# A change to a kernel

A Trainium2 kernel in raw Bass. Each change is traced through the code before it is run; then its result is given, and at the end why.

## The inputs

From the reference program:

~~~python
D_MODEL = 1024
BATCH = 1
SEQ = 1024
DEPTH = 2
DEC_BATCH = 8
DEC_SEQ = 8
PAST_LEN = 256
PAGE_SIZE = 128
N_HEADS_A = 8
HEAD_DIM = 64
WIDTH_A = N_HEADS_A * HEAD_DIM
N_GROUPS_B = 8
GROUP_DIM = 64
WIDTH_B = N_GROUPS_B * GROUP_DIM
CHUNK = 128
Q_BLOCK = 128
EPS = 1e-6
IN_COLS = 4 * WIDTH_A + N_HEADS_A + 3 * WIDTH_B + 2 * D_MODEL
kernel_name = "fox_gmlp_gated_hybrid_step"
_drawn_inputs = setup_inputs
def setup_inputs(seed: int = 0) -> dict:
    key = jax.random.key(seed)
    ks = jax.random.split(key, 20)
    n_pages = PAST_LEN // PAGE_SIZE
    n_used = DEC_BATCH * n_pages
    n_pool = n_used + n_used // 4
    f32 = jnp.float32
    nrm = lambda k, shape, s: jax.random.normal(k, shape, f32) * s
    page_table = jax.random.permutation(ks[0], n_pool)[:n_used].reshape(DEC_BATCH, n_pages).astype(jnp.int32)
    return {
        "x_prompt": nrm(ks[1], (BATCH, SEQ, D_MODEL), 1.0),
        "x_sample": nrm(ks[2], (DEC_BATCH, DEC_SEQ, D_MODEL), 1.0),
        "cache_k": nrm(ks[3], (DEPTH, n_pool, PAGE_SIZE, N_HEADS_A, HEAD_DIM), 1.0),
        "cache_v": nrm(ks[4], (DEPTH, n_pool, PAGE_SIZE, N_HEADS_A, HEAD_DIM), 1.0),
        "cache_logf": jax.nn.log_sigmoid(3.0 + nrm(ks[5], (DEPTH, n_pool, PAGE_SIZE, N_HEADS_A), 1.0)),
        "page_table": page_table,
        "norm_g": 1.0 + nrm(ks[6], (DEPTH, D_MODEL), 0.05),
        "w_in": nrm(ks[7], (DEPTH, D_MODEL, IN_COLS), D_MODEL ** -0.5),
        "b_forget": 3.0 + nrm(ks[8], (DEPTH, N_HEADS_A), 0.5),
        "q_norm_g": 1.0 + nrm(ks[9], (DEPTH, HEAD_DIM), 0.05),
        "k_norm_g": 1.0 + nrm(ks[10], (DEPTH, HEAD_DIM), 0.05),
        "v_norm_g": 1.0 + nrm(ks[11], (DEPTH, WIDTH_B), 0.05),
        "w_s": nrm(ks[12], (DEPTH, N_GROUPS_B, CHUNK, CHUNK), CHUNK ** -0.5),
        "b_s": 1.0 + nrm(ks[13], (DEPTH, N_GROUPS_B, CHUNK), 0.1),
        "w_proj_a": nrm(ks[14], (DEPTH, WIDTH_A, D_MODEL), WIDTH_A ** -0.5),
        "w_proj_b": nrm(ks[15], (DEPTH, WIDTH_B, D_MODEL), WIDTH_B ** -0.5),
        "w_out": nrm(ks[16], (DEPTH, D_MODEL, D_MODEL), D_MODEL ** -0.5),
    }
def setup_inputs(seed=0):
    import zlib
    import numpy as np
    out = dict(_drawn_inputs(seed))
    spreads = {}
    factors = {'cache_logf': 3.064, 'q_norm_g': 8.0}
    for name, (base, spread) in spreads.items():
        noise = np.random.default_rng([zlib.crc32(name.encode()), seed]).standard_normal(out[name].shape)
        drawn = base * np.exp(spread * noise) if base else spread * noise
        out[name] = __import__('jax').numpy.asarray(drawn.astype(out[name].dtype))
    for name, factor in factors.items():
        out[name] = (out[name] * factor).astype(out[name].dtype)
    return out
~~~

## The kernel

This version passes the check below. Parts that the changes do not touch are left out, as marked.

~~~python
import concourse.bass as bass
from concourse import mybir
from contextlib import ExitStack
F32 = mybir.dt.float32
F32R = mybir.dt.float32r
I32 = mybir.dt.int32
ALU = mybir.AluOpType
ACT = mybir.ActivationFunctionType
AX = mybir.AxisListType
P = 128
D = 1024
KT = D // P
SEQ, DEPTH, DB, DT, PAST = 1024, 2, 8, 8, 256
NS_TOK = DB * DT
NTOK = SEQ + NS_TOK
H, HD = 8, 64
WA = H * HD
PAIRS = H // 2
NT = SEQ // P + 1
# ... lines 20 to 22 left out
N_POOL, NPG = 20, PAST // P
EPS = 1e-6
C_Q, C_K, C_V, C_GA = 0, WA, 2 * WA, 3 * WA
C_F = 4 * WA
C_U = C_F + H
C_VB, C_GB = C_U + WA, C_U + 2 * WA
C_MA = C_U + 3 * WA
C_MB = C_MA + D
IN_COLS = C_MB + D
NEG = -float(2.0 ** 100)
GC = 0.044715
# ... lines 34 to 39 stand in the diff
    def __call__(self, name, shape, dt=F32):
        n = 4
        for s in shape[1:]:
            n *= s
        t = self.nc.alloc_sbuf_tensor_at(f"{self.tag}_{name}", shape, dt, offset=self.at)
        self.at += (n + 31) // 32 * 32
        return t
# ... lines 47 to 51 left out
        last = nc.tensor.matmul(out, sl, mh, start=False, stop=stop and i == n - 1)
# ... lines 53 to 55 left out
def shared_weights(nc, g):
    A = Region(nc, "aw", g.at_w)
    g.a_whi, g.a_wlo = A("whi", [P, KT, WID], F32R), A("wlo", [P, KT, WID], F32R)
# ... lines 59 to 63 left out
    M = Region(nc, "mw", g.me_at)
    g.m_whi, g.m_wlo = M("whi", [P, 6, 512], F32R), M("wlo", [P, 6, 512], F32R)
    g.o_w = Region(nc, "ow", g.b_at - 4 * 4096)("w", [P, 2 * KT, 2, 512], F32R)
# ... lines 67 to 69 left out
def first_tile(nc, g, t, out, ks):
    r = slice(t * P, (t + 1) * P)
    for k in ks:
        last = three(nc, out[:, 0:WID], [(g.h_hi[:, k, r], g.h_lo[:, k, r], g.a_whi[:, k, :], g.a_wlo[:, k, :])],
                     k == 0, k == KT - 1)
    return last
def all_through(eng, g):
    eng.wait_ge(g.pe_through, g.phases)
    eng.wait_ge(g.act_through, g.phases)
# ... lines 79 to 84 stand in the diff
                 src[:, 0:3 * WA].rearrange("p (s n) -> p s n", s=3)[:, :, p * P:(p + 1) * P]).then_inc(done, 16)
    sp.dma_start(out[:, 3 * P:WID], src[:, C_F:C_F + H]).then_inc(done, 16)
def x_rows(g, t):
    return row(g.xp2, t) if t < PT_ else g.xs2[:, :]
def rows_phase(nc, g, norm_g):
    R = Region(nc, "in", g.b_at)
    S = g.sem("i", 0)
    z_first = g.sem("a", 0)("z")
    NX, NR = 4, 4
# ... lines 94 to 105 left out
    made, gains_in, consts, w_hi, w_lo = S("made"), S("gains"), S("consts"), S("whi"), S("wlo")
# ... lines 107 to 157 left out
    def _(pool):
# ... lines 159 to 162 left out
        nc.gpsimd.affine_select(out=g.ident[:, :], in_=g.ident[:, :], compare_op=ALU.not_equal, fill=1.0,
                                base=0, pattern=[[-1, P]], channel_multiplier=1).then_inc(made, 1)
        nc.gpsimd.affine_select(out=mask[:, :], in_=mask[:, :], compare_op=ALU.is_ge, fill=NEG,
                                base=0, pattern=[[-1, P]], channel_multiplier=1).then_inc(made, 1)
# ... lines 167 to 232 left out
def output_phase(nc, l, g):
    R = Region(nc, "wo", g.free_rows + 2880)
    S = g.sem("w", l)
    FIRST, NX, NW, NST = 4, 4, 16, 4
# ... lines 237 to 242 left out
    R.at = g.b_at - 4 * 4096 + NW * 4096
    sqj = R("sqj", [P, D])
    ss, ms, rs, ex = R("ss", [P, 2]), R("ms", [P, 2]), R("rs", [P, 2]), R("ex", [P, 1])
    stage, stage_a = R("stage", [P, NST, 512]), R("stagea", [P, 4, WID])
    assert R.at <= g.end, (R.tag, R.at, g.end)
    a_whi, a_wlo = g.a_whi, g.a_wlo
# ... lines 249 to 254 left out
    aw_in, aw_hi, aw_lo = [S(f"aw{i}") for i in range(4)], S("awhi"), S("awlo")
    m_hi, m_lo, y_ps, y_ready = S("mhi"), S("mlo"), S("yps"), S("yready")
    ss_r, ms_r, rs_r, hn_r, tr_r, h_hi, h_lo, own = (S("ss"), S("ms"), S("rs"), S("hn"), S("tr"), S("hhi"),
                                                    S("hlo"), S("own"))
    normed = l + 1 < DEPTH
    z_first = g.sem("a", l + 1)("z") if normed else None
# ... lines 261 to 270 left out
    def _(sp):
        def load(t):
            if t >= NX:
                sp.wait_ge(y_out[t % NX], 16 * (t // NX))
                if normed:
# ... lines 276 to 278 left out
        for u in range(PRE_OUT, NW):
# ... lines 280 to 283 left out
                         .rearrange("a p n -> (a p) n")).then_inc(w_in[slot(u)], 16)
            if u == 7 and normed:
# ... lines 286 to 300 stand in the diff
    @block.scalar
    def _(act):
        def split_w(u):
            if u >= PRE_OUT:
                act.wait_ge(w_in[slot(u)], 16 * ((u - PRE_OUT) // NST + 1))
                nc.scalar.activation(whi[:, u, :], stage[:, slot(u), :], ACT.Copy).then_inc(w_hi, 1)
        def evac(t):
            act.wait_ge(tr_r, t + 1)
            for b in range(2):
                nc.scalar.activation(g.h_hi[:, 4 * b:4 * b + 4, t * P:t * P + ROWS[t]],
                                     hps[b][:, :].rearrange("p (k r) -> p k r", k=4)[:, :, 0:ROWS[t]],
                                     ACT.Copy).then_inc(h_hi, 1)
# ... lines 313 to 315 left out
        for t in range(FIRST, NT):
            r = slice(t * P, t * P + ROWS[t])
            nc.scalar.activation(g.h_hi[:, :, r], g.m[:, :, r], ACT.Copy, scale=0.5).then_inc(m_hi, 1)
        if not normed:
            return
        for t in range(NT):
            act.wait_ge(y_ready, t + 1)
            if t:
                act.wait_ge(ss_r, t)
                if t >= 2:
# ... lines 326 to 336 stand in the diff
    def _(pool):
        all_through(pool, g)
        g.sem.clear(pool)
        nc.gpsimd.memset(ex[:, :], -0.5).then_inc(own, 1)
        pool.wait_ge(own, 1)
        for u in range(PRE_OUT, NW, 2):
            pool.wait_ge(w_hi, u - PRE_OUT + 1)
            nc.gpsimd.tensor_tensor(wlo[:, u, :], stage[:, slot(u), :], whi[:, u, :].bitcast(F32),
                                    ALU.subtract).then_inc(w_lo_p, 1)
        if not normed:
            return
        for t in range(NT):
            pool.wait_ge(ms_r, t + 1)
            if t >= 2:
# ... lines 351 to 360 stand in the diff
        def split_w(u):
            if u >= PRE_OUT:
                dve.wait_ge(w_hi, u - PRE_OUT + 1)
                nc.vector.tensor_tensor(wlo[:, u, :], stage[:, slot(u), :], whi[:, u, :].bitcast(F32),
                                        ALU.subtract).then_inc(w_lo_v, 1)
        def evac(t):
            for b in range(2):
                r = slice(t * P, t * P + ROWS[t])
                dve.wait_ge(h_hi, 2 * t + b + 1)
                nc.vector.tensor_tensor(g.h_lo[:, 4 * b:4 * b + 4, r],
                                        hps[b][:, :].rearrange("p (k r) -> p k r", k=4)[:, :, 0:ROWS[t]],
                                        g.h_hi[:, 4 * b:4 * b + 4, r].bitcast(F32),
                                        ALU.subtract).then_inc(h_lo, 1)
# ... lines 374 to 376 left out
        for t in range(FIRST, NT):
            r = slice(t * P, t * P + ROWS[t])
            dve.wait_ge(m_hi, t - FIRST + 1)
            nc.vector.scalar_tensor_tensor(g.h_lo[:, :, r], g.m[:, :, r], 0.5, g.h_hi[:, :, r].bitcast(F32),
                                           ALU.mult, ALU.subtract).then_inc(m_lo, 1)
# ... lines 382 to 409 left out
    def _(pe):
# ... lines 411 to 419 left out
        def unit(t, half, k, out):
            r = slice(t * P, t * P + ROWS[t])
            u = half * KT + k
            return three(nc, out[0:ROWS[t], :], [(g.h_hi[:, k, r], g.h_lo[:, k, r], whi[:, u, :], wlo[:, u, :])],
                         k == 0, k == KT - 1)
        g.sem.cleared(pe)
        for k in range(KT):
            if k < PRE_OUT:
                pe.wait_ge(*g.out_units[k])
            wait_split(pe, k)
            pe.wait_ge(g.head_lo, k + 1)
            for t in range(FIRST):
                unit(t, 0, k, yps0[t])
        for t in range(NT):
            if t >= FIRST:
                pe.wait_ge(m_lo, t - FIRST + 1)
                pe.wait_ge(y_ready, t - FIRST + 1)
# ... lines 437 to 447 left out
        if normed:
            pe.wait_ge(aw_lo, KT)
# ... lines 450 to 457 left out
NHEAD = 3
FB = 2 * KT
NF = 4
class Filler:
# ... lines 462 to 464 left out
        self.at = 0
        self.split = 0
        self.open = False
# ... lines 468 to 473 left out
    def read(self, left):
        while len(self.unread) > left:
            f = self.unread.pop(0)
            self.plan.append(("E", f))
            self.unsaved.append(f)
# ... lines 479 to 481 left out
    def half(self):
        if self.at == len(self.pieces):
            return
        b, c, half = self.pieces[self.at]
        if half == 0:
            self.read(1)
        self.plan.append(("P", b, c, half))
        self.at += 1
        self.open = half == 0
        if half:
            self.spill(0)
            self.unread.append(3 * b + c)
            if c == 2:
                self.weights(2 * b + 2 + NF)
    def chunk(self):
        self.half()
        self.half()
    def before_z(self):
        if self.open:
            self.half()
        self.read(0)
    def end(self):
        while self.at < len(self.pieces):
            self.half()
        self.read(0)
        self.spill(0)
def attention_plan():
    plan = []
    fill = Filler(plan)
    for t in range(NT):
# ... lines 512 to 514 left out
        if t >= 3:
            fill.weights(min(t - 2, NF))
    plan += [("F",)]
# ... lines 518 to 529 stand in the diff
    plan += [("S", 0, 2)]
    fill.half()
    fill.read(0)
    plan += [("S", 0, 3)]
    fill.half()
    fill.half()
    after = {}
# ... lines 537 to 546 left out
        at = [3, 5, 7, 9, 11, 13, 15, 17, 19]
# ... lines 548 to 582 left out
def attention_phase(nc, l, g):
    plan = attention_plan()
    R = Region(nc, "at", g.free_attention)
    S = g.sem("a", l)
    NW, NST, NTH = KT, 4, 3
# ... lines 588 to 590 left out
    R.at = g.at_w + 2 * KT * WID * 4
# ... lines 592 to 596 left out
    qk, k_lo = R("qk", [P, NHEAD, 2, SEQ], F32R), R("klo", [P, NHEAD, SEQ], F32R)
# ... lines 598 to 613 left out
    ones = prob[0:H, SEQ:2 * SEQ]
    order, chunk_at, nchunk = {}, {}, 0
    count = {}
    for s in plan:
        order[s] = count.get(s[0], 0)
        count[s[0]] = order[s] + 1
# ... lines 620 to 668 left out
        first, last = sorted(((2 * p) % NHEAD, (2 * p + 1) % NHEAD))
# ... lines 670 to 755 left out
        last = count["Z"]
# ... lines 757 to 873 left out
    def _(pool):
        own = [0]
        def link(ins):
            own[0] += 1
            ins.then_inc(pool_own, 1)
            pool.wait_ge(pool_own, own[0])
# ... lines 880 to 922 left out
    normed = set()
# ... lines 924 to 934 left out
    def _(dve):
        own = [0]
        def link(ins):
            own[0] += 1
            ins.then_inc(dve_own, 1)
            dve.wait_ge(dve_own, own[0])
# ... lines 941 to 1167 left out
def spatial_phase(nc, l, g):
    R = Region(nc, "sg", g.b_at)
    S = g.sem("s", l)
    NST = 3
    stage = R("stage", [P, NST, 512])
    assert R.at == g.b_at + 6144
# ... lines 1174 to 1176 left out
    vh, vl = R("vh", [P, 2, WA], F32R), R("vl", [P, 2, WA], F32R)
    ws = R("ws", [P, H, P])
    w_hi_s, w_lo_s = R("wshi", [P, H, P], F32R), R("wslo", [P, H, P], F32R)
    g2, gvb = R("g2", [P, WA]), R("gvb", [P, WA])
    sqv, thv = R("sqv", [P, WA]), R("thv", [P, WA])
    vs = R("vs", [64, WA])
    bs = R("bs", [P, PAIRS, P])
    wb, wbT = R("wb", [64, H, 64]), R("wbT", [64, H, 64])
    ss, ms, rs, ex = (R(x, [P, 1]) for x in ("ss", "ms", "rs", "ex"))
    assert R.at <= g.end - 4480, (R.at, g.end)
# ... lines 1187 to 1192 stand in the diff
    pt_in, l_in = S("pt"), S("lp")
    cst, cst2, ws_in, wb_z, ws_m, ws_ps, ws_hi, ws_lo, wb_ps, wb_r = (S(x) for x in (
        "cst", "cst2", "ws", "wbz", "wsm", "wsps", "wshi", "wslo", "wbps", "wbr"))
    z_ready, sq_r, w3_r, th_r, g2_r, ss_r, ms_r, rs_r, vb_r, vh_r, vl_r, g_ps, g_r, out = (S(x) for x in (
        "z", "sq", "w3", "th", "g2", "ss", "ms", "rs", "vb", "vh", "vl", "gps", "gr", "out"))
    g.unit_lo, g.gate_free, g.first_free = w_lo, g2_r, g_r
    block = g.block
    @block.sync
    def _(sp):
        all_through(sp, g)
        sp.dma_start(ws[:, :, :], g.w_s[bass.ds(l, 1), :, :, :].rearrange("a g t s -> t (a g) s")).then_inc(ws_in, 16)
        sp.dma_start(gvb[:, :], g.v_norm_g[bass.ds(l, 1), :].to_broadcast([P, WA])).then_inc(cst, 16)
        for p in range(PAIRS):
            for hh in range(2):
                sp.dma_start(bs[HD * hh:HD * hh + HD, p, :],
                             g.b_s[bass.ds(l, 1), 2 * p + hh, :].to_broadcast([HD, P])).then_inc(cst, 16)
        sp.dma_start(g.pages[:, :], g.page_table[:, :]).then_inc(pt_in, 16)
        sp.wait_ge(wb_z, 1)
        for b in range(DB):
            sp.dma_start(wb[DT * b:DT * b + DT, :, DT * b:DT * b + DT],
                         g.w_s[bass.ds(l, 1), :, 0:DT, 0:DT].rearrange("a g t s -> t (a g) s")).then_inc(cst2, 16)
        for u in range(PRE_BRANCH):
            if u >= NST:
                sp.wait_ge(w_lo, u - NST + 1)
# ... lines 1217 to 1219 left out
        for b in range(DB):
            for i in range(NPG):
                at = sp.value_load(g.pages[0:1, NPG * b + i:NPG * b + i + 1], min_val=0, max_val=N_POOL - 1)
                sp.dma_start(g.lp[:, i, b * H:(b + 1) * H],
                             g.cache_logf[bass.ds(l, 1), bass.ds(at, 1), :, :]
                             .rearrange("a c p n -> (a c p) n")).then_inc(l_in, 16)
        for t in range(NT):
# ... lines 1227 to 1229 left out
            sp.wait_ge(g_r, t + 1)
# ... lines 1231 to 1233 left out
        sp.wait_ge(l_in, 16 * DB * NPG)
        sp.sem_inc(g.sp_through, 1)
    @block.scalar
    def _(act):
# ... lines 1238 to 1240 left out
        for t in range(NT):
            n = ROWS[t]
            if t == 1:
                for i in range(2):
                    act.wait_ge(ws_ps, i + 1)
                    nc.scalar.activation(w_hi_s[:, 4 * i:4 * i + 4, :],
                                         wps[i][:, :].rearrange("p (g t) -> p g t", g=4), ACT.Copy).then_inc(ws_hi, 1)
                act.wait_ge(wb_ps, 1)
                nc.scalar.activation(wbT[:, :, :], gps[0][0:64, :].rearrange("p (g t) -> p g t", g=H),
                                     ACT.Copy).then_inc(wb_r, 1)
            z = zps[t % 2][0:n, :]
            act.wait_ge(z_ready, t + 1)
            if t:
                act.wait_ge(w3_r, t)
                act.wait_ge(g2_r, t)
# ... lines 1256 to 1259 left out
            act.wait_ge(g2_r, t + 1)
# ... lines 1261 to 1264 left out
            if t < PT_:
# ... lines 1266 to 1268 left out
                nc.scalar.activation(vh[:, t % 2, :], g2[:, :], ACT.Copy).then_inc(vh_r, 1)
            if 2 <= t < 2 + PRE_BRANCH:
                u = t - 2
                act.wait_ge(w_in[u % NST], 16 * (u // NST + 1))
                nc.scalar.activation(b_whi[:, u, :], stage[:, u % NST, :], ACT.Copy).then_inc(w_hi, 1)
        act.drain().then_inc(g.act_through, 1)
    @block.gpsimd
    def _(pool):
        n_ = [0]
        linked = S("pown")
        def link(ins):
# ... lines 1280 to 1285 stand in the diff
        link(nc.gpsimd.memset(ex[:, :], -0.5))
        pool.wait_ge(ws_in, 16)
        link(nc.gpsimd.affine_select(out=ws[:, :, :], in_=ws[:, :, :], compare_op=ALU.is_ge, fill=0.0, base=0,
                                     pattern=[[0, H], [-1, P]], channel_multiplier=1))
        pool.wait_ge(cst2, 16 * DB)
        link(nc.gpsimd.affine_select(out=wb[:, :, :], in_=wb[:, :, :], compare_op=ALU.is_ge, fill=0.0, base=0,
                                     pattern=[[0, H], [-1, 64]], channel_multiplier=1))
        pool.sem_inc(ws_m, 1)
        for t in range(NT):
# ... lines 1295 to 1298 left out
            if 2 <= t < 2 + PRE_BRANCH:
                u = t - 2
# ... lines 1301 to 1306 stand in the diff
        def gating(t):
            dve.wait_ge(g_ps, t + 1)
# ... lines 1309 to 1315 left out
            else:
                for p in range(PAIRS):
                    for hh in range(2):
                        r = slice(HD * hh, HD * hh + HD)
                        last = nc.vector.tensor_tensor(
                            sT[r, p, SEQ:NTOK].rearrange("p (b t) -> p b t", t=DT),
                            gps[2 * (t % 2)][r, P * p + 64 * hh:P * p + 64 * hh + 64].rearrange("p (b t) -> p b t", t=DT),
                            bs[r, p, 0:DT].unsqueeze(1).to_broadcast([HD, DB, DT]), ALU.add)
            last.then_inc(g_r, 1)
        all_through(dve, g)
        dve.wait_ge(ws_m, 2)
        for t in range(NT):
            n = ROWS[t]
            if t == 1:
                for i in range(2):
                    dve.wait_ge(ws_hi, i + 1)
                    nc.vector.tensor_tensor(w_lo_s[:, 4 * i:4 * i + 4, :], wps[i][:, :].rearrange("p (g t) -> p g t", g=4),
                                            w_hi_s[:, 4 * i:4 * i + 4, :].bitcast(F32), ALU.subtract).then_inc(ws_lo, 1)
# ... lines 1334 to 1339 left out
            nc.vector.scalar_tensor_tensor(g2[0:n, :], thv[0:n, :], 1.0, z, ALU.add, ALU.mult).then_inc(g2_r, 1)
# ... lines 1341 to 1354 left out
    def _(pe):
# ... lines 1356 to 1383 left out
        def first_piece(c):
            at, n = CHUNKS[c]
            for k in range(KT):
                kk = slice(k % 4 * P, k % 4 * P + P)
                if c == 0 and k % 4 == 0:
                    pe.wait_ge(w_lo, k // 4 + 1)
# ... lines 1390 to 1395 left out
        g.sem.cleared(pe)
        for t in range(NT):
            n = ROWS[t]
            r = slice(t * P, t * P + n)
            if t >= 2:
                pe.wait_ge(g2_r, t - 1)
# ... lines 1402 to 1416 left out
        pe.wait_ge(g2_r, NT - 1)
        first_piece(1)
        gating(NT - 1)
# ... lines 1420 to 1426 stand in the diff
    plan = []
    halves = [(i, half) for i in range(len(pieces)) for half in range(2)]
    def half():
        i, part = halves.pop(0)
        if i == 3 and part == 0:
            plan.append(("M",))
        plan.append(("P", i, part))
        if part:
            plan.append(("E", i))
            if i and pieces[i - 1][0] != "U":
                plan.append(("H", i - 1))
        if i % 3 == 2 and 2 * (i // 3 + 2) + part < 2 * len(pieces) // 3:
            plan.append(("W", 2 * (i // 3 + 2) + part))
        if i in (30, 33):
            plan.append(("W", 2 * (i // 3 + 2) + part))
# ... lines 1442 to 1469 left out
def branches_phase(nc, l, g):
    R = Region(nc, "br", g.free_gate)
    S = g.sem("g", l)
    pieces, plan = branches_plan()
    NW, NST = 4, 3
# ... lines 1475 to 1480 left out
    prob, probT = R("prob", [64, PAST + 64]), R("probT", [P, NPG, 64])
    own_p = Region(nc, "br", g.a_at + (2 * PAIRS - 1) * NTOK * 4)("own", [64, DB, 64])
# ... lines 1483 to 1496 stand in the diff
    NU = 2 * len(pieces) // 3
    nth = {p: sum(q[0] == p[0] for q in pieces[:i]) for i, p in enumerate(pieces)}
    cbn = [sum(q[0] != "U" for q in pieces[:i]) for i in range(len(pieces))]
    w_in = [S(f"win{i}") for i in range(NST)]
# ... lines 1501 to 1507 stand in the diff
        "kps", "kT", "qps", "b", "e", "p", "rps", "pT", "vps", "o"))
    own_v, fills = S("own"), S("fills")
    unit_lo, first_free = g.unit_lo, g.first_free
    g.merge_units = [(w_lo_v if u % 2 else w_lo_p, (NU + u - PRE_BRANCH) // 2 + 1) for u in range(PRE_MERGE)]
    g.c_lo, g.o_r, g.piece_free = c_lo, o_r, (g2_r, len(pieces))
    def wait_split(eng, u):
        if u >= PRE_BRANCH:
            eng.wait_ge(w_lo_v if u % 2 else w_lo_p, (u - PRE_BRANCH) // 2 + 1)
# ... lines 1516 to 1523 left out
        at, n = CHUNKS[c]
# ... lines 1525 to 1528 left out
    def _(sp):
# ... lines 1530 to 1551 left out
        def load_k(b):
# ... lines 1553 to 1556 left out
            for i in range(NPG):
                sp.dma_start(kpg[:, b % NK, i, :],
                             g.cache_k[bass.ds(l, 1), bass.ds(page(b, i), 1), :, :]
                             .rearrange("a c p n -> (a c p) n")).then_inc(k_in[b % NK], 16)
        def load_v(b):
            if b >= NV:
                sp.wait_ge(v_ps, b - NV + 1)
            for i in range(NPG):
                sp.dma_start(vpg[:, b % NV, i, :],
                             g.cache_v[bass.ds(l, 1), bass.ds(page(b, i), 1), :, :]
                             .rearrange("a c p n -> (a c p) n")).then_inc(v_in[b % NV], 16)
# ... lines 1568 to 1588 left out
                elif x == "A" and m + 2 < 3 * PAIRS:
                    load_a(m + 2)
# ... lines 1591 to 1630 stand in the diff
                if u % 2 == 0:
                    pool.wait_ge(w_hi, u - PRE_BRANCH + 1)
                    nc.gpsimd.tensor_tensor(lo_of(u), stage[:, slot(u), :], hi_of(u).bitcast(F32),
                                            ALU.subtract).then_inc(w_lo_p, 1)
            elif s[0] == "H":
                hi, lo, src = hi_lo(s[1])
                pool.wait_ge(c_hi, cbn[s[1]] + 1)
                nc.gpsimd.tensor_tensor(lo, src, hi.bitcast(F32), ALU.subtract).then_inc(c_lo, 1)
        pool.drain().then_inc(g.pool_through, 1)
    @block.scalar
    def _(act):
        for s in plan:
            if s[0] == "M":
                all_through(act, g)
            elif s[0] == "W":
# ... lines 1646 to 1648 left out
                if u >= NU:
                    act.wait_ge(k_ps, DB)
                    act.wait_ge(q_ps, DB)
                    act.wait_ge(v_ps, DB)
                elif half:
                    act.wait_ge(z_ready, 3 * blk + 3)
                else:
# ... lines 1656 to 1662 stand in the diff
                        dst = qbd[r, p, :, :].rearrange("p b (q h) -> p b q h", h=H)[:, :, :, 2 * p + hh]
                        src = g.qk_s[r, 0, p, :].rearrange("p (b q) -> p b q", q=DT)
                        nc.scalar.activation(dst, src, ACT.Copy).then_inc(qbd_r, 1)
# ... lines 1666 to 1683 left out
            elif s[0] == "H":
                hi, lo, src = hi_lo(s[1])
                act.wait_ge(e_out, s[1] + 1)
                nc.scalar.activation(hi, src, ACT.Copy).then_inc(c_hi, 1)
            elif s[0] == "K":
# ... lines 1689 to 1693 left out
                nc.scalar.activation(kT[:, b % 2, :, P:2 * P], kps[1][:, :].rearrange("p (c r) -> p c r", c=4),
                                     ACT.Copy).then_inc(kT_r, 1)
# ... lines 1696 to 1705 left out
    def _(dve):
        n_own = [0]
        def link(ins):
            n_own[0] += 1
            ins.then_inc(own_v, 1)
            dve.wait_ge(own_v, n_own[0])
# ... lines 1712 to 1721 stand in the diff
                    dve.wait_ge(w_hi, u - PRE_BRANCH + 1)
                    nc.vector.tensor_tensor(lo_of(u), stage[:, slot(u), :], hi_of(u).bitcast(F32),
                                            ALU.subtract).then_inc(w_lo_v, 1)
            elif s[0] == "D":
                dve.wait_ge(d_ps, 1)
                nc.vector.tensor_copy(later[:, :], dps[0:64, 0:PAST])
                nc.vector.tensor_copy(newc[:, :], dps[0:H, PAST:PAST + 64]).then_inc(d_done, 1)
            elif s[0] == "E":
# ... lines 1730 to 1737 left out
                nc.vector.scalar_tensor_tensor(th[:, 0:n], th[:, 0:n], 1.0, z, ALU.add, ALU.mult).then_inc(g2_r, 1)
                dve.wait_ge(g2_r, i + 1)
                if x == "U":
# ... lines 1741 to 1747 left out
                    dve.sem_inc(s_used, 1)
# ... lines 1749 to 1774 left out
            elif s[0] == "R":
# ... lines 1776 to 1780 left out
                nc.vector.tensor_copy(own_p[:, b, :], pps[0:64, 2 * 64:3 * 64]).then_inc(pT_r, 1)
            elif s[0] == "O":
                dve.wait_ge(v_ps, DB + 1)
# ... lines 1784 to 1790 left out
    def _(pe):
        g.sem.cleared(pe)
        for s in plan:
            if s[0] == "D":
                pe.wait_ge(zq, 1)
                nc.tensor.matmul(dps[0:64, 0:P], g.lp[:, 0, :], above, start=True, stop=False)
                nc.tensor.matmul(dps[0:64, 0:P], g.lp[:, 1, :], ones, start=False, stop=True)
# ... lines 1798 to 1804 stand in the diff
                i, half = s[1:]
                if i < 3:
# ... lines 1807 to 1810 left out
                if half == 0 and i >= 3:
                    pe.wait_ge(g2_r, i - 2)
                if i == 3:
                    pe.wait_ge(unit_lo, u + 1)
# ... lines 1815 to 1826 left out
            elif s[0] == "K":
                b = s[1]
                pe.wait_ge(k_in[b % NK], 16 * NPG * (b // NK + 1))
                if b:
                    pe.wait_ge(kT_r, b)
                else:
                    pe.wait_ge(first_free, NT)
# ... lines 1834 to 1875 left out
            elif s[0] == "O":
                pe.wait_ge(pT_r, DB)
# ... lines 1878 to 1883 left out
def merge_phase(nc, l, g):
    R = Region(nc, "me", g.free_rows)
    S = g.sem("m", l)
    NW, NST, NG = 6, 3, 4
# ... lines 1888 to 1894 left out
    NU = KT * PER
# ... lines 1896 to 1899 left out
    FIRST, LAST = PRE_MERGE, NU + PRE_OUT
    def slot(u):
        return (u - FIRST) % NST
# ... lines 1903 to 1906 left out
    def wait_split(eng, u):
        if u >= FIRST:
            eng.wait_ge(w_lo_v if u % 2 else w_lo_p, (u - FIRST) // 2 + 1)
    p_ready, m_a, m_b, m_r, k_hi, k_lo = S("p"), S("ma"), S("mb"), S("mr"), S("khi"), S("klo")
    head = slice(0, 512)
    c_lo, o_r, piece_free, merge_units = g.c_lo, g.o_r, g.piece_free, g.merge_units
    g.head_lo = k_lo
    g.out_units = [(w_lo_v if u % 2 else w_lo_p, (NU + u - FIRST) // 2 + 1) for u in range(PRE_OUT)]
    def banks(i):
        return (4, 6, 0, 2)[i % 4]
    block = g.block
    @block.sync
    def _(sp):
        def gates(j):
            if j >= KT:
                return
            if j >= NG:
                sp.wait_ge(m_b, 3 * (j - NG + 1))
# ... lines 1925 to 1929 left out
        for u in range(FIRST, LAST):
# ... lines 1931 to 1941 left out
        sp.sem_inc(g.sp_through, 1)
    @block.scalar
    def _(act):
        all_through(act, g)
        for u in range(FIRST, LAST):
            act.wait_ge(w_in[slot(u)], 16 * ((u - FIRST) // NST + 1))
# ... lines 1948 to 1965 left out
    def _(dve):
# ... lines 1967 to 1971 left out
        def head_lo(k):
# ... lines 1973 to 2001 left out
    def _(pe):
        g.sem.cleared(pe)
        for i, (j, c) in enumerate(steps):
            at, n = CHUNKS[c]
            b = banks(i)
            if i >= 4:
                pe.wait_ge(m_b, i - 3)
# ... lines 2009 to 2014 left out
            for x, (hi, lo) in enumerate(((g.a_hi, g.a_lo), (g.b_hi, g.b_lo))):
                u = PER * j + x
                if u < FIRST and c == 0:
# ... lines 2018 to 2028 left out
    pass
# ... lines 2030 to 2036 stand in the diff
        if key not in self.of:
            self.of[key], self.open[key] = {}, ExitStack()
        def named(name):
            if name not in self.of[key]:
                self.of[key][name] = self.open[key].enter_context(self.nc.semaphore(f"{letter}{l}_{name}"))
            return self.of[key][name]
        return named
    def numbers(self, key):
        nums = sorted(s.num for s in self.of[key].values())
        firsts = [n for n in nums if n - 1 not in nums]
        return [range(a, next(b for b in range(a, 999) if b not in nums)) for a in firsts]
    def clear(self, pool):
        if len(self.order) >= 3:
            for r in self.numbers(self.order[-3]):
                pool.sem_clear(r)
# ... lines 2052 to 2060 stand in the diff
        return [r for key in self.order[-2:] for r in self.numbers(key)]
def program(nc, x_prompt, x_sample, cache_k, cache_v, cache_logf, page_table, norm_g, w_in, b_forget, q_norm_g,
# ... lines 2063 to 2082 left out
    g.gains = nc.dram_tensor("gains", (DEPTH + 1, D), F32, kind="Internal").ap()
# ... lines 2084 to 2088 left out
    with ctx:
        g.pe_through, g.act_through, g.dve_through, g.pool_through, g.sp_through, done = (
            ctx.enter_context(nc.semaphore(f"{x}_through")) for x in ("pe", "act", "dve", "pool", "sp", "cleared"))
        g.sem = Semaphores(nc, done)
        g.phases = 0
        def phase(letter, l, build, *args):
            g.sem.order.append((letter, l))
            build(*args)
            g.sem.release()
# ... lines 2098 to 2100 left out
        K = Region(nc, "keep", (nc.sbuf_base + 31) // 32 * 32)
# ... lines 2102 to 2104 left out
        g.pages = K("pages", [1, DB * NPG], I32)
        g.free = K.at
        A = Region(nc, "keepa", K.at)
        g.logf = A("logf", [P, NT, H])
        g.qk_s = A("qks", [P, 2, PAIRS, NS_TOK])
        g.v_s = A("vs", [NS_TOK, WA])
        g.free_attention = A.at
        g.a_s = A("as", [P, PAIRS, NS_TOK])
        g.lp = A("lp", [P, NPG, DB * H])
        g.free_gate = A.at
        ab = 2 * PAIRS * NTOK * 4
        E = Region(nc, "end", g.end - ab)
        g.a_hi, g.a_lo = E("ahi", [P, PAIRS, NTOK], F32R), E("alo", [P, PAIRS, NTOK], F32R)
        g.a_at, g.b_at = g.end - ab, g.end - 2 * ab
        B = Region(nc, "endb", g.b_at)
        g.b_hi, g.b_lo = B("bhi", [P, PAIRS, NTOK], F32R), B("blo", [P, PAIRS, NTOK], F32R)
# ... lines 2121 to 2128 stand in the diff
            end = g.end
            for l in range(DEPTH):
# ... lines 2131 to 2137 left out
        with nc.Block() as block:
            @block.gpsimd
            def _(pool):
                for r in g.sem.left():
                    pool.sem_clear(r)
                for own in (g.pe_through, g.act_through, g.dve_through, g.pool_through, g.sp_through, done):
# ... lines 2144 to 2163 left out
~~~

## The check

Each version is built for the chip and then run in the instruction-level simulator with its race detector on. The run must end, and the outputs must be finite and agree with the reference within bounds. A version can fail by a data race, a semaphore race, a deadlock, NaN or inf, wrong values, a read of memory that it has not written, or a refusal by the build. The simulator fills memory that was never written with NaN and refuses most reads of bytes that still belong to an earlier tile.

## Change 1, to the kernel above

~~~diff
--- before.py
+++ after.py
@@ -34,6 +34,7 @@
 GS = 0.7978845608028654
 WID = 3 * P + H
 PRE_BRANCH, PRE_MERGE, PRE_OUT = 4, 4, 4
+NK, NV = 3, 2
 class Region:
     def __init__(self, nc, tag, start):
         self.nc, self.tag, self.at = nc, tag, start
@@ -79,6 +80,13 @@
     eng.wait_ge(g.dve_through, g.phases)
     eng.wait_ge(g.pool_through, g.phases)
     eng.wait_ge(g.sp_through, g.phases)
+def decode_tensors(nc, g):
+    R = Region(nc, "dec", g.at_w + (KT - 2) * 4096)
+    g.selb, g.selh, g.smask = R("selb", [64, DB, 64]), R("selh", [H, 64]), R("smask", [64, DB, 64])
+    assert R.at <= g.me_at, (R.at, g.me_at)
+    g.kpg = Region(nc, "br", g.me_at)("k", [P, NK, NPG, WA])
+    last = g.kpg[:, NK - 1, 0, :]
+    g.above, g.ones, g.nub = last[:, 0:P], last[:, P:2 * P], last[0:64, 2 * P:2 * P + 64]
 def load_pair(sp, g, l, p, k, out, done):
     src = g.w_in[bass.ds(l, 1), k * P:(k + 1) * P, :].rearrange("a p n -> (a p) n")
     sp.dma_start(out[:, 0:3 * P].rearrange("p (s n) -> p s n", s=3),
@@ -286,15 +294,17 @@
                 sp.dma_start(gain[:, :], g.gains[bass.ds(l + 1, 1), :].to_broadcast([P, D])).then_inc(consts, 16)
             if u >= 8 and u % 2:
                 load((u - 8) // 2)
+        for k in range(4):
+            if normed:
+                load_pair(sp, g, l + 1, 0, k, stage_a[:, k, :], aw_in[k])
         for t in range(NT):
             sp.wait_ge(y_ready, t + 1)
             sp.dma_start(y_rows(t), xt[0:ROWS[t], t % NX, :]).then_inc(y_out[t % NX], 16)
             if t + NX < NT:
                 load(t + NX)
-            if normed and t < KT:
-                if t >= 4:
-                    sp.wait_ge(aw_lo, t - 3)
-                load_pair(sp, g, l + 1, 0, t, stage_a[:, t % 4, :], aw_in[t % 4])
+            if normed and t + 4 < KT:
+                sp.wait_ge(aw_lo, t + 1)
+                load_pair(sp, g, l + 1, 0, t + 4, stage_a[:, t % 4, :], aw_in[t % 4])
         for i in range(NX):
             sp.wait_ge(y_out[i], 16 * ((NT - i + NX - 1) // NX))
         sp.sem_inc(g.sp_through, 1)
@@ -326,11 +336,12 @@
                     act.wait_ge(ms_r, t - 1)
             nc.scalar.activation(sqj[0:ROWS[t], :], xt[0:ROWS[t], t % NX, :], ACT.Square,
                                  accum_out=ss[0:ROWS[t], t % 2:t % 2 + 1]).then_inc(ss_r, 1)
+            if t < KT:
+                act.wait_ge(m_lo, NT - FIRST)
+                act.wait_ge(aw_in[t % 4], 32 * (t // 4 + 1))
+                nc.scalar.activation(a_whi[:, t, :], stage_a[:, t % 4, :], ACT.Copy).then_inc(aw_hi, 1)
             if t:
                 evac(t - 1)
-                act.wait_ge(m_lo, NT - FIRST)
-                act.wait_ge(aw_in[(t - 1) % 4], 32 * ((t - 1) // 4 + 1))
-                nc.scalar.activation(a_whi[:, t - 1, :], stage_a[:, (t - 1) % 4, :], ACT.Copy).then_inc(aw_hi, 1)
         evac(NT - 1)
         act.drain().then_inc(g.act_through, 1)
     @block.gpsimd
@@ -351,10 +362,10 @@
                 pool.wait_ge(hn_r, t - 1)
             nc.gpsimd.tensor_tensor(rs[0:ROWS[t], t % 2:t % 2 + 1], ms[0:ROWS[t], t % 2:t % 2 + 1],
                                     ex[0:ROWS[t], :], ALU.pow).then_inc(rs_r, 1)
-            if t:
-                pool.wait_ge(aw_hi, t)
-                nc.gpsimd.tensor_tensor(a_wlo[:, t - 1, :], stage_a[:, (t - 1) % 4, :],
-                                        a_whi[:, t - 1, :].bitcast(F32), ALU.subtract).then_inc(aw_lo, 1)
+            if t < KT:
+                pool.wait_ge(aw_hi, t + 1)
+                nc.gpsimd.tensor_tensor(a_wlo[:, t, :], stage_a[:, t % 4, :],
+                                        a_whi[:, t, :].bitcast(F32), ALU.subtract).then_inc(aw_lo, 1)
         pool.drain().then_inc(g.pool_through, 1)
     @block.vector
     def _(dve):
@@ -518,12 +529,16 @@
     fill.half()
     plan += [("X", 0, NT - 2)]
     fill.half()
+    fill.half()
+    fill.read(0)
     plan += [("W", 1, k) for k in range(2)]
-    fill.chunk()
+    fill.half()
     plan += [("X", 0, NT - 1), ("C",), ("N", 0)]
     for i in range(1, 4):
+        fill.half()
+        fill.read(0)
         plan += [("W", 1, k) for k in (2 * i, 2 * i + 1)]
-        fill.chunk()
+        fill.half()
     fill.read(0)
     plan += [("S", 0, 0), ("S", 0, 1)]
     fill.half()
@@ -1187,6 +1202,7 @@
     zps, wps, gps = g.value_banks, g.bank[2:4], g.bank[4:8]
     g.unit_banks = [wps[0], zps[1], zps[0]]
     value_taken, value_units = g.value_taken, g.value_units
+    constants_done = g.sem("g", l)("zq")
     u_ready, u_used = g.sem("g", l)("z"), g.sem("g", l)("wu")
     w_in = [S(f"win{i}") for i in range(NST)]
     w_hi, w_lo = S("whi"), S("wlo")
@@ -1280,6 +1296,38 @@
             n_[0] += 1
             ins.then_inc(linked, 1)
             pool.wait_ge(linked, n_[0])
+        above, ones, nub, selb, selh, smask = g.above, g.ones, g.nub, g.selb, g.selh, g.smask
+        sm4 = smask[:, :, :].rearrange("p b (c t) -> p b c t", t=DT)
+        def constants(part):
+            if part == 0:
+                link(nc.gpsimd.memset(ones, 1.0))
+                link(nc.gpsimd.affine_select(out=above, in_=ones, compare_op=ALU.is_gt, fill=0.0, base=0,
+                                             pattern=[[-1, P]], channel_multiplier=1))
+            elif part == 1:
+                link(nc.gpsimd.memset(nub, -1.0))
+                link(nc.gpsimd.affine_select(out=nub, in_=nub, compare_op=ALU.is_ge, fill=0.0, base=0,
+                                             pattern=[[1, 64]], channel_multiplier=-1))
+                link(nc.gpsimd.affine_select(out=nub.rearrange("p (b t) -> p b t", t=DT),
+                                             in_=nub.rearrange("p (b t) -> p b t", t=DT),
+                                             compare_op=ALU.is_ge, fill=0.0, base=0,
+                                             pattern=[[-DT, DB], [0, DT]], channel_multiplier=1))
+            elif part == 2:
+                link(nc.gpsimd.affine_select(out=selh[:, :].rearrange("p (q h) -> p q h", h=H),
+                                             in_=ones[0:H, 0:64].rearrange("p (q h) -> p q h", h=H),
+                                             compare_op=ALU.is_equal, fill=0.0, base=0,
+                                             pattern=[[0, DT], [-1, H]], channel_multiplier=1))
+                link(nc.gpsimd.memset(selb[:, :, :], 1.0))
+                link(nc.gpsimd.affine_select(out=selb[:, :, :].rearrange("p b (q h) -> p b q h", h=H),
+                                             in_=selb[:, :, :].rearrange("p b (q h) -> p b q h", h=H),
+                                             compare_op=ALU.is_equal, fill=0.0, base=0,
+                                             pattern=[[-H, DB], [0, DT], [-1, H]], channel_multiplier=1))
+            elif part == 3:
+                link(nc.gpsimd.memset(smask[:, :, :], 0.0))
+                link(nc.gpsimd.affine_select(out=sm4, in_=sm4, compare_op=ALU.is_equal, fill=NEG, base=0,
+                                             pattern=[[-1, DB], [1, DB], [0, DT]], channel_multiplier=0))
+                link(nc.gpsimd.affine_select(out=sm4, in_=sm4, compare_op=ALU.is_ge, fill=NEG, base=0,
+                                             pattern=[[0, DB], [0, DB], [-H, DT]], channel_multiplier=1))
+                pool.sem_inc(constants_done, 1)
         all_through(pool, g)
         g.sem.clear(pool)
         nc.gpsimd.memset(wb[:, :, :], 0.0).then_inc(wb_z, 1)
@@ -1301,6 +1349,8 @@
                 pool.wait_ge(w_hi, u + 1)
                 nc.gpsimd.tensor_tensor(b_wlo[:, u, :], stage[:, u % NST, :], b_whi[:, u, :].bitcast(F32),
                                         ALU.subtract).then_inc(w_lo, 1)
+            if 3 <= t < 7:
+                constants(t - 3)
         pool.drain().then_inc(g.pool_through, 1)
     @block.vector
     def _(dve):
@@ -1420,7 +1470,6 @@
         pe.wait_ge(g2_r, NT)
         first_piece(2)
         pe.drain().then_inc(g.pe_through, 1)
-NK, NV = 3, 2
 def branches_plan():
     pieces = [(x, j, c) for j in range(PAIRS) for x in "UB" for c in range(3)]
     pieces += [("A", j, c) for j in range(PAIRS) for c in range(3)]
@@ -1483,14 +1532,14 @@
     qbd = R("qbd", [P, PAIRS, DB, 64])
     later = R("later", [64, PAST])
     newc = R("newc", [H, 64])
-    selb, selh, smask = R("selb", [64, DB, 64]), R("selh", [H, 64]), R("smask", [64, DB, 64])
+    selb, selh, smask = g.selb, g.selh, g.smask
     nmx, sm, rc = R("nmx", [64, 1]), R("sm", [64, 1]), R("rc", [64, 1])
-    assert R.at <= g.me_at, (R.at, g.me_at)
-    R.at = g.me_at
-    kpg, vpg = R("k", [P, NK, NPG, WA]), R("v", [P, NV, NPG, WA])
+    assert R.at <= g.at_w + (KT - 2) * 4096, R.at
+    R.at = g.me_at + NK * NPG * WA * 4
+    kpg, vpg = g.kpg, R("v", [P, NV, NPG, WA])
     kT = R("kT", [P, 2, PAIRS, PAST])
     assert R.at <= g.b_at - 4 * 4096, (R.at, g.b_at)
-    above, ones, nub = (kpg[:, NK - 1, 0, 0:P], kpg[:, NK - 1, 0, P:2 * P], kpg[0:64, NK - 1, 0, 2 * P:2 * P + 64])
+    above, ones, nub = g.above, g.ones, g.nub
     zps, kps, qps, pps, vps = g.unit_banks, g.bank[3:5], g.bank[5], g.bank[6], g.bank[7]
     dps = qps
     columns = {"U": C_U, "B": C_GB, "A": C_GA}
@@ -1501,7 +1550,7 @@
     w_hi, w_lo_p, w_lo_v, w_used = S("whi"), S("wlop"), S("wlov"), S("wu")
     s_in, a_in = [S("sin0"), S("sin1")], [S("ain0"), S("ain1")]
     k_in, v_in = [S(f"k{i}") for i in range(NK)], [S(f"v{i}") for i in range(NV)]
-    cst, zq, qbd_r, d_ps, d_done = S("cst"), S("zq"), S("qbd"), S("dps"), S("dd")
+    zq, qbd_r, d_ps, d_done = S("zq"), S("qbd"), S("dps"), S("dd")
     z_ready, sq_r, w3_r, th_r, g2_r, e_out, s_used, c_hi, c_lo = (S(x) for x in (
         "z", "sq", "w3", "th", "g2", "eo", "su", "chi", "clo"))
     k_ps, kT_r, q_ps, b_r, e_r, p_r, r_ps, pT_r, v_ps, o_r = (S(x) for x in (
@@ -1591,40 +1640,8 @@
         sp.sem_inc(g.sp_through, 1)
     @block.gpsimd
     def _(pool):
-        n = [0]
-        def link(ins):
-            n[0] += 1
-            ins.then_inc(cst, 1)
-            pool.wait_ge(cst, n[0])
-        def constants():
-            link(nc.gpsimd.memset(ones, 1.0))
-            link(nc.gpsimd.affine_select(out=above, in_=ones, compare_op=ALU.is_gt, fill=0.0, base=0,
-                                         pattern=[[-1, P]], channel_multiplier=1))
-            link(nc.gpsimd.memset(nub, -1.0))
-            link(nc.gpsimd.affine_select(out=nub, in_=nub, compare_op=ALU.is_ge, fill=0.0, base=0,
-                                         pattern=[[1, 64]], channel_multiplier=-1))
-            link(nc.gpsimd.affine_select(out=nub.rearrange("p (b t) -> p b t", t=DT),
-                                         in_=nub.rearrange("p (b t) -> p b t", t=DT),
-                                         compare_op=ALU.is_ge, fill=0.0, base=0,
-                                         pattern=[[-DT, DB], [0, DT]], channel_multiplier=1))
-            link(nc.gpsimd.affine_select(out=selh[:, :].rearrange("p (q h) -> p q h", h=H),
-                                         in_=ones[0:H, 0:64].rearrange("p (q h) -> p q h", h=H),
-                                         compare_op=ALU.is_equal, fill=0.0, base=0,
-                                         pattern=[[0, DT], [-1, H]], channel_multiplier=1))
-            pool.wait_ge(fills, 2)
-            link(nc.gpsimd.affine_select(out=selb[:, :, :].rearrange("p b (q h) -> p b q h", h=H),
-                                         in_=selb[:, :, :].rearrange("p b (q h) -> p b q h", h=H),
-                                         compare_op=ALU.is_equal, fill=0.0, base=0,
-                                         pattern=[[-H, DB], [0, DT], [-1, H]], channel_multiplier=1))
-            sm4 = smask[:, :, :].rearrange("p b (c t) -> p b c t", t=DT)
-            link(nc.gpsimd.affine_select(out=sm4, in_=sm4, compare_op=ALU.is_equal, fill=NEG, base=0,
-                                         pattern=[[-1, DB], [1, DB], [0, DT]], channel_multiplier=0))
-            link(nc.gpsimd.affine_select(out=sm4, in_=sm4, compare_op=ALU.is_ge, fill=NEG, base=0,
-                                         pattern=[[0, DB], [0, DB], [-H, DT]], channel_multiplier=1))
-            pool.sem_inc(zq, 1)
         all_through(pool, g)
         g.sem.clear(pool)
-        constants()
         for s in plan:
             if s[0] == "W":
                 u = s[1]
@@ -1656,7 +1673,7 @@
                     act.wait_ge(w_used, blk + 1)
                 nc.scalar.activation(hi_of(u), stage[:, slot(u), :], ACT.Copy).then_inc(w_hi, 1)
             elif s[0] == "D":
-                act.wait_ge(fills, 3)
+                act.wait_ge(fills, 2)
                 for p in range(PAIRS):
                     for hh in range(2):
                         r = slice(HD * hh, HD * hh + HD)
@@ -1712,10 +1729,8 @@
         for s in plan:
             if s[0] == "M":
                 all_through(dve, g)
-                nc.vector.memset(selb[:, :, :], 1.0).then_inc(fills, 1)
-                nc.vector.memset(smask[:, :, :], 0.0).then_inc(fills, 1)
+                nc.vector.memset(own_p[:, :, :], 0.0).then_inc(fills, 1)
                 nc.vector.memset(qbd[:, :, :, :], 0.0).then_inc(fills, 1)
-                nc.vector.memset(own_p[:, :, :], 0.0).then_inc(fills, 1)
             elif s[0] == "W":
                 u = s[1]
                 if u % 2:
@@ -1798,7 +1813,7 @@
                 nc.tensor.matmul(dps[0:64, P:2 * P], g.lp[:, 1, :], above, start=True, stop=True)
                 nc.tensor.matmul(dps[0:H, PAST:PAST + 64], g.logf[0:NS_TOK, PT_, :], nub,
                                  start=True, stop=True).then_inc(d_ps, 1)
-                pe.wait_ge(fills, 4)
+                pe.wait_ge(fills, 1)
                 nc.tensor.matmul(vps[:, :], g.v_s[:, 0:P], own_p[:, :, :].rearrange("p b n -> p (b n)"),
                                  start=True, stop=False)
             elif s[0] == "P":
@@ -2030,7 +2045,7 @@
 class Semaphores:
     def __init__(self, nc, done):
         self.nc, self.done = nc, done
-        self.of, self.open, self.count = {}, {}, 0
+        self.of, self.open, self.count, self.ahead = {}, {}, 0, 0
         self.order = []
     def __call__(self, letter, l):
         key = (letter, l)
@@ -2052,9 +2067,10 @@
             self.count += 1
             pool.sem_inc(self.done, 1)
     def cleared(self, pe):
-        if self.count:
-            pe.wait_ge(self.done, self.count)
+        if self.ahead:
+            pe.wait_ge(self.done, self.ahead)
     def release(self):
+        self.ahead = self.count
         if len(self.order) >= 3:
             self.open[self.order[-3]].close()
     def left(self):
@@ -2121,8 +2137,9 @@
         g.m = Region(nc, "m", K.at)("m", [P, KT, NTOK])
         g.free_rows = K.at + KT * NTOK * 4
         g.at_w = g.free_attention + 4 * 2048
-        g.me_at = K.at + 41344
+        g.me_at = K.at + 41504
         shared_weights(nc, g)
+        decode_tensors(nc, g)
         g.bank = [ctx.enter_context(nc.psum_tensor(f"bank{i}", [P, 512], F32)) for i in range(8)]
         with nc.Block() as g.block:
             phase("i", 0, rows_phase, nc, g, norm_g)
~~~

### Trace

1. The hunks in order.
- `NK, NV` move to the top. `decode_tensors` gives `selb`, `selh`, `smask`, `kpg`, `above`, `ones`, `nub` fixed addresses.
- Output phase: the first four `load_pair` calls are issued before the y loop. The `a_whi` and `a_wlo` work moves from index t-1 to index t.
- `attention_plan`: filler halves and `read(0)` move ahead of the `("W", 1, k)` entries.
- Spatial phase: Pool builds the constants in parts at t = 3..6 and increments `zq`, opened early under key `("g", l)`.
- Branches: constants, `cst` and two fills go; the `fills` thresholds change from 3 to 2 and from 4 to 1.
- `Semaphores`: `cleared` waits for `ahead`, the count at the last release.
- `me_at` goes from 41344 to 41504; `decode_tensors(nc, g)` is called.

2. Bytes, relative to `K.at`. `logf` is 9*8*4 = 288, `qk_s` 2*4*64*4 = 2048, `v_s` 2048, so `free_attention` = 4384 and `at_w` = 4384 + 8192 = 12576. `selb` starts at 12576 + 6*4096 = 37152. It takes 2048, `selh` 256, `smask` 2048, ending at 41504. That equals `me_at`, so the assertion holds with 0 bytes left. `kpg` is 3*2*512*4 = 12288 at `me_at`, and `vpg` resumes at `me_at + NK*NPG*WA*4`, the same 12288. The hidden branch tensors must end by 37152; before, 4352 bytes of constants sat among them below 41344, so they ended by 36992. This fits.

3. Does anything live at those bytes while Pool writes them in the spatial phase? `a_whi` and `a_wlo` take 8*392*4 = 12544 each, ending at `at_w` + 25088 = 37664, which overlaps `selb` by 512 bytes. They are used in attention, and Pool passes `all_through` before `constants(0)`. The value weights and `b_whi` have their addresses in left-out lines; the printed lines do not settle those. `m_whi` at `me_at` is a merge buffer, later than D.

4. Constants by part. Part 0: `memset(ones)`, then `above` from `ones`, each followed by `link`'s wait. Part 1 is `nub`. Part 2 reads `ones[0:H, 0:64]`, written in part 0. `selb` and `smask` are now filled by Pool itself before their selects. All are SBUF, legal for GpSimd. `zq` is incremented after the last linked wait, so completion is covered. `4` parts against `3 <= t < 7` gives t-3 = 0..3; all run.

5. Can the key `("g", l)` be damaged by a clear? `clear` acts on `order[-3]`; when s is current, g is not in `order` at all. The same key already supplies `z` and `wu` in this phase. The S("zq") of the branches phase returns the same semaphore. No clear falls between the increment and the wait.

6. Fills. DVE now issues `own_p` (1) then `qbd` (2). PE needs `own_p` and waits for 1; ACT needs `qbd` and waits for 2. The order matches. `fills` 1 also follows DVE's `all_through`, so bank 7 (`vps`, formerly `gps[3]`) is free.

7. PE step D waits `zq` 1, which no longer implies Pool's branch-phase `all_through`. It reads `g.lp`, loaded by SP in the spatial phase. Is that load ordered? DVE passes M, which includes `sp_through`, before E of piece 3; PE at P 6 waits `g2_r` for 4, so a D after P 6 is ordered. The position of D is in left-out lines. For bank 5 the spatial gating of tile 8 reuses one of the two banks of tile 6 (bank 4), which favours tile 6's reads being over, though that wait is not printed.

8. Output phase counts. SP issues loads 0..3, each two DMAs, so `aw_in[k]` reaches 32. ACT t = 0 waits `aw_in[0]` 32 and t = 4 waits 64. SP at t = 0 waits `y_ready` 1 and `aw_lo` 1, then loads index 4 into slot 0. `aw_lo` 1 comes from Pool t = 0 after `aw_hi` 1, from ACT t = 0. At t = 3 index 7 is loaded into slot 3, and ACT t = 7 waits for it. t = 8 does no conversion. Total `aw_lo` = 8 = `KT`, as PE requires. No cycle appears.

9. `a_whi` at 12576 overlaps `g.m` (0..34816). ACT waits `m_lo` for NT-FIRST = 5 before the first write at t = 0, and `k_lo` has read the head in merge, behind `all_through`. DVE issues the five `m_lo` instructions before its y work, so the wait is met.

10. Plan halves. Before: 1 + 2 + 3*2 = 9. Now: 1 + 1 + 1 + 3*2 = 9. `read(0)` only drains finished pieces, also with a half open. The same pieces are computed, and each is read once.

11. `cleared`. Release at the end of phase N-1 closes N-3, whose numbers Pool cleared in N-1. Phase N may reuse these. `ahead` is the count including that clear, so PE waits exactly for the clear that matters. The clear in N concerns N-2, whose numbers are reused in N+1, where `ahead` has grown. Pool clears after `pe_through` shows phase N-1 finished, so PE has no pending wait on N-2.

12. Losing the current-phase wait also lets PE enter a phase before the other engines finish the last one. Merge takes `c_lo`, `o_r`, `piece_free` and `merge_units` from branches; K waits `first_free` NT; output waits `g.out_units` and `head_lo`. These are explicit cross-phase waits. The thinnest spot is output's `unit(t, 0, 0, yps0[t])`: after merge's step 23 only `m_b` 20 is known from PE's own wait, and the guard is `head_lo` 1. The head split overwrites `h_hi[:, :, 0:512]` and likely belongs near the end of merge. Bank choice and DVE order are in left-out lines; no conflict is shown.

13. Weighed: output counts, the plan, fills, constants and semaphore reuse all close. The riskiest new access is PE's early entry, at `yps0` and at D's `g.lp`; the `head_lo` wait and the `g2_r` chain past M are the lines expected to close them. A PSUM or SBUF race is the main alternative. The forecast is a pass.

Verdict before the run: it passes the check (chance of passing: 66 in 100).

### Result

The version failed with a data race.

~~~text
RaceCondition: Single-core race (core 0)
READ(keepa_lp_59) without proper synchronization with prior op WRITE(keepa_lp_59) that updates s0_lp to 16, but this READ only waited on s0_lp >= 0. The prior op is SDMA packets on HWDGE queue of SP (qSPDynamicHW) engines 0,1,2,3,4,5,6,7,8,9,10,11,12,13,14,15 (#329 on engine 0).
Prior Instruction I-7824 :  SP DMACopy out=[dt.float32@keepa_lp_59_set:[[128, 128], [1, 8]], R64[SP_bcreg0_lo:SP_bcreg0_hi]] in=[dt.float32@in_cache_logf_set:R[SP_tmp_7822][[8, 128], [1, 8]], R64[SP_bcreg0_lo:SP_bcreg0_hi]] queue=qSPDynamicHW mode=Copy oob_is_err=True cce_op=AluOpType.bypass single_packet=False ant_dge_precooked=True  update:S[s0_lp]+=16
Current Instruction I-10337 :  PE Matmult wait:S[g0_zq]>=1 out=[dt.float32@bank5_set:[[512, 64], [1, 128]]] in=[dt.float32@br_k_78_set+2048:[[3072, 128], [1, 128]], dt.float32@keepa_lp_59_set:[[128, 128], [1, 64]]] start_tensor_calc=True stop_tensor_calc=False tile_size=(128, 64) tile_position=(0, 0) 
~~~

## Why change 1 failed

Another version passed the same check. Against the failing version:

~~~diff
--- before.py
+++ after.py
@@ -434,6 +434,7 @@
             return three(nc, out[0:ROWS[t], :], [(g.h_hi[:, k, r], g.h_lo[:, k, r], whi[:, u, :], wlo[:, u, :])],
                          k == 0, k == KT - 1)
         g.sem.cleared(pe)
+        pe.wait_ge(g.merged, 3 * KT - 2)
         for k in range(KT):
             if k < PRE_OUT:
                 pe.wait_ge(*g.out_units[k])
@@ -1211,7 +1212,7 @@
         "cst", "cst2", "ws", "wbz", "wsm", "wsps", "wshi", "wslo", "wbps", "wbr"))
     z_ready, sq_r, w3_r, th_r, g2_r, ss_r, ms_r, rs_r, vb_r, vh_r, vl_r, g_ps, g_r, out = (S(x) for x in (
         "z", "sq", "w3", "th", "g2", "ss", "ms", "rs", "vb", "vh", "vl", "gps", "gr", "out"))
-    g.unit_lo, g.gate_free, g.first_free = w_lo, g2_r, g_r
+    g.unit_lo, g.first_free, g.pages_in = w_lo, g_r, (l_in, 16 * DB * NPG)
     block = g.block
     @block.sync
     def _(sp):
@@ -1556,7 +1557,7 @@
     k_ps, kT_r, q_ps, b_r, e_r, p_r, r_ps, pT_r, v_ps, o_r = (S(x) for x in (
         "kps", "kT", "qps", "b", "e", "p", "rps", "pT", "vps", "o"))
     own_v, fills = S("own"), S("fills")
-    unit_lo, first_free = g.unit_lo, g.first_free
+    unit_lo, first_free, pages_in = g.unit_lo, g.first_free, g.pages_in
     g.merge_units = [(w_lo_v if u % 2 else w_lo_p, (NU + u - PRE_BRANCH) // 2 + 1) for u in range(PRE_MERGE)]
     g.c_lo, g.o_r, g.piece_free = c_lo, o_r, (g2_r, len(pieces))
     def wait_split(eng, u):
@@ -1808,6 +1809,7 @@
         for s in plan:
             if s[0] == "D":
                 pe.wait_ge(zq, 1)
+                pe.wait_ge(*pages_in)
                 nc.tensor.matmul(dps[0:64, 0:P], g.lp[:, 0, :], above, start=True, stop=False)
                 nc.tensor.matmul(dps[0:64, 0:P], g.lp[:, 1, :], ones, start=False, stop=True)
                 nc.tensor.matmul(dps[0:64, P:2 * P], g.lp[:, 1, :], above, start=True, stop=True)
@@ -1925,7 +1927,7 @@
     p_ready, m_a, m_b, m_r, k_hi, k_lo = S("p"), S("ma"), S("mb"), S("mr"), S("khi"), S("klo")
     head = slice(0, 512)
     c_lo, o_r, piece_free, merge_units = g.c_lo, g.o_r, g.piece_free, g.merge_units
-    g.head_lo = k_lo
+    g.head_lo, g.merged = k_lo, m_b
     g.out_units = [(w_lo_v if u % 2 else w_lo_p, (NU + u - FIRST) // 2 + 1) for u in range(PRE_OUT)]
     def banks(i):
         return (4, 6, 0, 2)[i % 4]
~~~

The message names PE's first `D` matmul, which reads `g.lp[:, 0, :]` with `above` into bank5. It waits only `g0_zq >= 1`. The write is an SP load of `cache_logf` into `g.lp`, counted on `s0_lp`.

In the passing kernel, `zq` was incremented in the branches phase after Pool's `all_through`. That includes `sp_through`, which SP raises after `sp.wait_ge(l_in, 16 * DB * NPG)`, that is 16*8*2 = 256. `cleared` gave the same cover, because it waited for Pool's clear of the current phase, also behind `all_through`.

The change removed both. `zq` now rises in the spatial phase, after `smask`, on a Pool chain that never waits on `l_in`. `cleared` now waits only for `ahead`, an earlier count. PE can therefore reach `D` with nothing showing that the loads landed.

The repair exports `(l_in, 16 * DB * NPG)` as `g.pages_in`, and `pe.wait_ge(*pages_in)` before the matmuls makes PE wait for all sixteen DMAs. This is a cure, not a silenced check.

The deciding rule is the DMA skill page's: only the full completion count means the data has landed. A chip has no other order here, so stale `lp` could be read there. How often timing would expose it is not run.

The trace in hindsight. Step 7 found the exact place and the lost guarantee: `zq` "no longer implies Pool's branch-phase `all_through`", and `g.lp` is loaded by SP. It then closed the doubt with a condition, "a D after P 6 is ordered", although nothing printed put `D` there. Step 13 promoted that condition to the line "expected to close" it. The printed `D` branch held only the `zq` wait ahead of its `g.lp` matmuls (the `fills` wait comes after them), and neither the new Pool chain behind `zq` nor the reduced `cleared` leads to `l_in`; the message confirms that the read had no such wait.

Step 12 correctly counted that PE's own waits reach only `m_b` 20, yet trusted `head_lo` without a line tying it to the bank evacuations. The passing version adds `pe.wait_ge(g.merged, 3 * KT - 2)`, which is `m_b` 22: steps 20 and 21, on banks 4 and 5 and banks 6 and 7, must then be evacuated. The failing version lacks it; a second race there is possible, but the banks of `yps0` and the place of `k_lo` in DVE's order are in left-out lines, and it is not run. The passing version does not have that gap.

The byte sums, the `aw_lo` counts and the `fills` order recount correctly.

To carry over. When a semaphore increment moves to an earlier phase, or a phase-entry wait is weakened, list every buffer the old wait covered transitively. For each DMA-filled one, find a printed wait chain from its full completion count to the reader.
